# A change to a kernel

A Trainium2 kernel in raw Bass. Each change is traced through the code before it is run; then its result is given, and at the end why.

## The inputs

From the reference program:

~~~python
D_MODEL = 1024
BATCH = 1
SEQ = 512
DEPTH = 1
MEM_LEN = 256
RMS_EPS = 1e-6
SB_HEADS = 16
SB_HEAD_DIM = 64
SB_WIDTH = SB_HEADS * SB_HEAD_DIM
SB_BLOCK = 128
SSM_EXPAND = 2
SSM_INNER = SSM_EXPAND * D_MODEL
SSM_HEAD_DIM = 64
SSM_HEADS = SSM_INNER // SSM_HEAD_DIM
SSM_GROUPS = 4
SSM_STATE = 128
SSM_CONV = 4
SSM_CHUNK = 128
SSM_CONV_DIM = SSM_INNER + 2 * SSM_GROUPS * SSM_STATE
XA_HEADS = 4
XA_HEAD_DIM = D_MODEL // XA_HEADS
FFN_HIDDEN = ((8 * D_MODEL + 767) // 768) * 256
IN_SIZES = (SB_WIDTH, SB_WIDTH, SB_WIDTH, SSM_INNER, SSM_CONV_DIM, SSM_HEADS, D_MODEL, D_MODEL)
IN_WIDTH = 3 * SB_WIDTH + SSM_INNER + SSM_CONV_DIM + SSM_HEADS + 2 * D_MODEL
D_MIX = D_MODEL
ATT_HEADS = 8
ATT_KV_HEADS = 2
ATT_HEAD_DIM = 64
WINDOW = 128
ATT_BLOCK = 128
GLA_HEADS = 4
GLA_DK = 64
GLA_DV = 128
GLA_GATE_RANK = 16
GLA_TAU = 16.0
GLA_CHUNK = 64
PEER_HEADS = 8
PEER_QDIM = 256
N_KEYS = 128
N_EXPERTS = N_KEYS * N_KEYS
PEER_TOPK = 16
PEER_BLOCK = 128
NORM_EPS = 1e-6
def setup_inputs(seed=0):
    out = dict(first_inputs(seed))
    for name, value in second_inputs(seed + 1).items():
        if name != "x":
            out[name + "_2"] = value
    return out
def setup_inputs(seed=0):
    import zlib
    import numpy as np
    out = dict(_drawn_inputs(seed))
    spreads = {}
    factors = {'conv_b': 6.051,
     'g_ssm_norm': 4.271,
     'g_post_mix': 3.417,
     'g_pre_xa': 4.412,
     'g_mem': 2.973,
     'g_post_xa': 4.338,
     'g_pre_ffn': 4.05,
     'g_post_ffn': 5.765,
     'b_ada_2': 7.166,
     'norm1_w_2': 8.0,
     'attn_sinks_2': 35.856,
     'gla_gate_up_2': 2.737,
     'gla_gate_bias_2': 8.0,
     'gla_norm_w_2': 8.0,
     'norm2_w_2': 8.0,
     'peer_wq_2': 7.557,
     'peer_subkeys_2': 7.551,
     'peer_u_2': 8.0,
     'peer_v_2': 7.494,
     'final_norm_w_2': 7.352}
    for name, (base, spread) in spreads.items():
        noise = np.random.default_rng([zlib.crc32(name.encode()), seed]).standard_normal(out[name].shape)
        drawn = base * np.exp(spread * noise) if base else spread * noise
        out[name] = __import__('jax').numpy.asarray(drawn.astype(out[name].dtype))
    for name, factor in factors.items():
        out[name] = (out[name] * factor).astype(out[name].dtype)
    return out
~~~

## The kernel

This version passes the check below. Parts that the changes do not touch are left out, as marked.

~~~python
import numpy as np
import concourse.bass as bass
from concourse import mybir
F32 = mybir.dt.float32
F32R = mybir.dt.float32r
U32 = mybir.dt.uint32
ACT = mybir.ActivationFunctionType
ALU = mybir.AluOpType
AX = mybir.AxisListType.X
P = 128
D = 1024
T = 512
NT = T // P
KD = D // P
MEM = 256
# ... lines 16 to 53 left out
C_IOTA = C_SWA + 2 * P
C_END = C_IOTA + P
def constant_matrices():
    r = np.arange(P)[:, None]
    c = np.arange(P)[None, :]
    parts = [r == c, -(r >= c).astype(np.float32), -np.ones((P, P)), r <= c, r > c, np.ones((P, P))]
    for level in range(LEVELS):
        half = 1 << level
        parts.append((r // (2 * half) == c // (2 * half)) & (r % (2 * half) < half) & (c % (2 * half) >= half))
    parts.append(np.where(c > r, 0.0, -1e30))
    parts.append(np.where(c <= r, 0.0, -1e30))
    parts.append(np.broadcast_to(np.arange(P), (P, P)))
    return np.concatenate([np.asarray(x, np.float32) for x in parts], axis=1)
V_PRE, V_MEM, V_XA, V_FFN, V_N1, V_N2, V_C = (KD * i for i in range(7))
V_SSM = 7 * KD
V_CB = V_SSM + 16
V_CW = V_CB + 24
V_BADA = V_CW + 96
V_GLAN = V_BADA + 48
# ... lines 73 to 78 stand in the diff
        view = w.rearrange("(k p) n -> p k n", p=P)
        first = len(chunks)
        for k0 in range(0, ktiles, WK):
            kn = min(WK, ktiles - k0)
            chunks.append((len(groups), k0, kn, [(view[:, k0:k0 + kn, c0:c1], dst, c1 - c0) for c0, c1, dst in segments]))
        groups.append((name, first, len(chunks) - 1, jobs, evac))
    def plain(name, w, c0, n, ktiles=KD, jobs=4, evac="av"):
        for i in range(n):
            group(f"{name}{i}", w, [(c0 + 512 * i, c0 + 512 * i + 512, 0)], ktiles, jobs, evac)
    def vector_chunks(w, i):
        view = w.rearrange("(k p) n -> p k n", p=P)
        for k0 in range(0, KD, WK):
            chunks.append((None, k0, WK, [(view[:, k0:k0 + WK, 512 * i:512 * i + 512], 0, 512)]))
    w_in, w_in2 = a["w_in"], a["w_in_2"]
    plain("q", w_in, OFF_Q, 2)
    plain("k", w_in, OFF_K, 2)
    plain("v", w_in, OFF_V, 2)
    plain("br", a["w_br_att"], 0, 2)
    plain("ga", w_in, OFF_GA, 2, evac="a")
    plain("xbc", w_in, OFF_XBC, 6, evac="a")
    group("dt", w_in, [(OFF_DT, OFF_DT + P, 0)], jobs=1, evac="a")
    plain("z", w_in, OFF_Z, 4, evac="a")
    plain("gs", w_in, OFF_GS, 2, evac="a")
    plain("bs", a["w_br_ssm"], 0, 2, 16, evac="v")
    plain("mix", a["w_mix_out"], 0, 2, evac="v")
    plain("xk", a["w_xkv"], 0, 2)
    plain("xv", a["w_xkv"], 1024, 2)
    plain("xq", a["w_xq"], 0, 2)
# ... lines 107 to 114 stand in the diff
    group("in2", w_in2, [(OFF2_GK, OFF2_GK + 256, 0), (OFF2_AK + 64, OFF2_AK + 128, 256), (OFF2_AK, OFF2_AK + 64, 320),
                         (OFF2_GLR, OFF2_GLR + 16, 384)])
    group("in3", w_in2, [(OFF2_GG, OFF2_GG + 512, 0)], evac="a")
    group("in4", w_in2, [(OFF2_GV, OFF2_GV + 512, 0)])
    plain("out", a["w_out_2"], 0, 2, evac="v")
    plain("pq", a["peer_wq_2"], 0, 4, evac="a")
    return groups, chunks
def build_program(nc, a, out):
    from contextlib import ExitStack
    GROUPS, CHUNKS = weight_stream(a)
    G = {name: g for g, (name, *_) in enumerate(GROUPS)}
    acc_before = [sum(x[3] for x in GROUPS[:g]) for g in range(len(GROUPS) + 1)]
    act_evacs = [sum("a" in x[4] for x in GROUPS[:g]) for g in range(len(GROUPS) + 1)]
    dve_evacs = [sum("v" in x[4] for x in GROUPS[:g]) for g in range(len(GROUPS) + 1)]
    last_of_group = {x[2]: g for g, x in enumerate(GROUPS)}
    landed_count = [16 * sum(len(CHUNKS[m][3]) for m in range(n % WSLOTS, n + 1, WSLOTS)) for n in range(len(CHUNKS))]
    plain = [c[0] is not None for c in CHUNKS]
    open_chunks_before = [sum(plain[m] and m not in last_of_group for m in range(n)) for n in range(len(CHUNKS) + 1)]
    plain_before = [sum(plain[:n]) for n in range(len(CHUNKS) + 1)]
# ... lines 134 to 139 left out
    with ExitStack() as ctx:
        def sem(name):
            return ctx.enter_context(nc.semaphore(name))
        CONST = 16512
# ... lines 144 to 150 left out
        A = M + 16 * KB
        TT = A + 48 * KB
# ... lines 153 to 155 left out
        vec = at("vec", CONST, 8, [P, V_END])
# ... lines 157 to 172 left out
        smx = stat[:, 64:72]
# ... lines 174 to 229 left out
        mem_n = at("mem_n", TT, 16, [P, 2, D])
        mhi = at("mhi", A, 32, [P, KD, MEM], F32R)
        mlo = at("mlo", A, 40, [P, KD, MEM], F32R)
        kx = at("kx", A, 16, [P, KD, MEM])
        vx = at("vx", A, 24, [P, 2, D])
        qx = at("qx", A, 32, [P, KD, T])
        px = at("px", TT, 16, [P, 2, 4, MEM])
        ptx = at("ptx", TT, 0, [P, 8, T])
# ... lines 238 to 324 left out
        ps = ctx.enter_context(nc.psum_tensor("ps", [P, 8, 512], F32))
        def b4(bank, n=4):
            return ps[:, bank, :].rearrange("p (n c) -> p n c", n=n)
# ... lines 328 to 364 left out
        S = {}
        def s(name):
            if name not in S:
                S[name] = sem(name)
            return S[name]
        def row_count(b, k):
            r = 16 * b + k
            return r % RING, r // RING + 1
        def tile_count(m):
            return m % STREAM, stream_base[m % STREAM] + 16 * (m // STREAM + 1)
        def block_of(kind, t, h):
            return BLOCKS.index((kind, t, h))
        def top_done(t, h):
            return TOP_ORDER.index((t, h)) + 1
        def used(eng, n):
            if n in last_of_group:
                eng.wait_ge(acc_ready, acc_before[last_of_group[n] + 1])
            else:
                eng.wait_ge(w_used, open_chunks_before[n + 1])
        def go_of(c, h):
            return ps[:, 2 * (c // 2) + h % 2, 256 * (c % 2) + P * (h // 2):256 * (c % 2) + P * (h // 2) + P]
        def bank_of(first, k):
            return (4 * (G[first] % 2) + k) % 8
        def part_count(r, half, i):
# ... lines 389 to 394 stand in the diff
            x_tiles = a["x"][0].rearrange("(i p) d -> p i d", p=P)
            for i in range(0, NT, 2):
                sp.dma_start(x_res[:, i:i + 2, :], x_tiles[:, i:i + 2, :]).then_inc(x_landed[i // 2], 16)
            sp.dma_start(cst[:], a["cst"]).then_inc(consts_landed, 16)
            sp.dma_start(vec[:], a["vec"]).then_inc(consts_landed, 16)
            sp.dma_start(row[:, 0:R_END], a["row"].broadcast_to((P, R_END))).then_inc(consts_landed, 16)
            for n in range(NCHUNK):
                _, _, kn, segments = CHUNKS[n]
                if n >= WSLOTS:
                    if plain[n - WSLOTS]:
                        sp.wait_ge(w_lo, plain_before[n - WSLOTS + 1])
                    else:
                        sp.wait_ge(s("vector_used"), vector_before[n - WSLOTS + 1])
                for src, dst, width in segments:
                    sp.dma_start(wraw[:, n % WSLOTS, 0:kn, dst:dst + width], src).then_inc(landed[n % WSLOTS], 16)
            sp.wait_ge(tr_ready, KD * 5)
            for m in range(2 * NKEYS):
                if m < STREAM:
                    sp.wait_ge(w_hi, plain_before[max(range(m, NCHUNK, WSLOTS)) + 1])
# ... lines 414 to 433 left out
        def scalar_program(act):
            steps = [0]
            rounded = [0]
            def link(ins):
                steps[0] += 1
                ins.then_inc(act_step, 1)
                act.wait_ge(act_step, steps[0])
            def round_upto(n_last):
                while rounded[0] <= min(n_last, NCHUNK - 1):
# ... lines 443 to 450 left out
                    act.activation(whi[:, n % WSLOTS, 0:kn, :], wraw[:, n % WSLOTS, 0:kn, :], ACT.Copy).then_inc(w_hi, 1)
            def group(g, jobs, evac):
                round_upto(ahead(GROUPS[g][2]))
                for j in jobs:
                    acc_wait(act, g, j)
                    ins = evac(j, 4 * (g % 2) + j)
                ins.then_inc(act_evac, 1)
            def to_features(dst, base_tile, scale=1.0, n=T):
                return lambda j, bank: act.activation(dst[:, base_tile + j, :], ps[:, bank, 0:n], ACT.Copy, scale=scale)
            def to_tokens(dst, half):
                return lambda j, bank: act.activation(dst[:, j, 512 * half:512 * half + 512], ps[:, bank, :], ACT.Copy)
# ... lines 462 to 498 left out
            def rms_round(r, gain, first):
                for k in range(KD):
                    act.wait_ge(tr_ready, KD * r + k + 1)
                    act.activation(hhi[:, k, :], ps[:, bank_of(first, k), :], ACT.Copy, scale=vec[:, gain + k:gain + k + 1]).then_inc(h_hi, 1)
# ... lines 503 to 511 left out
            for i in range(2):
                group(G[f"q{i}"], (0, 1), to_features(q_t, 4 * i, SB_DIM ** -0.5))
            for i in range(2):
                group(G[f"k{i}"], (0, 1), to_features(k_t, 4 * i))
# ... lines 516 to 518 left out
            def log_part(h):
# ... lines 520 to 526 left out
                link(act.activation(sb_l[:, h % 2, :], sb_l[:, h % 2, :], ACT.Exp, scale=-1.0))
                act.activation(sb_l[:, h % 2, :], sb_l[:, h % 2, :], ACT.Ln, bias=1.0).then_inc(l_ready, 1)
            def weights_part(h):
                zb = 3 * (h % 2)
                act.wait_ge(tail_ready, h + 1)
                act.activation(sb_w[:, h % 2, 0:512], ps[:, zb, :], ACT.Exp)
                act.activation(sb_w[:, h % 2, 512:1024], ps[:, zb + 1, :], ACT.Exp)
                act.activation(sb_w[:, h % 2, 1024:1280], ps[:, zb + 2, 0:256], ACT.Exp).then_inc(w_ready, 1)
            def round_heads(hp):
                act.wait_ge(o_ready, 2 * hp + 2)
                act.activation(ohi[:, hp, :], ps[:, 6 + hp % 2, :], ACT.Copy).then_inc(o_hi, 1)
# ... lines 538 to 545 left out
            for i in range(2):
                group(G[f"br{i}"], (0, 1), to_features(attbr, 4 * i))
            for i in range(2):
                group(G[f"ga{i}"], range(4), lambda j, bank: act.activation(gate_a[:, 4 * i + j, :], ps[:, bank, :], ACT.Sigmoid))
            def silu_tiles(f):
                dst = [xst, xst, xst, xst, b_t, c_t][f]
                for j in range(4):
# ... lines 553 to 555 left out
                    act.activation(dst[:, j, :], cacc[:, j, :], ACT.Silu, bias=vec[:, V_CB + 4 * f + j:V_CB + 4 * f + j + 1]).then_inc(s("xs_ready"), 1)
            def x_tokens(f):
                for j in range(2):
                    act.wait_ge(s("xtr_ready"), 4 * f + j + 1)
                    act.activation(xs[:, :, P * (4 * f + j):P * (4 * f + j + 1)], b4(4 * (G[f"xbc{f}"] % 2) + j), ACT.Copy).then_inc(s("xtok_ready"), 1)
            for f in range(6):
                if f == 0:
                    act.wait_ge(s("merged_done"), 8)
                def copy_raw(j, bank):
                    if f >= 1:
                        act.wait_ge(s("conv_ready"), 4 * f)
                    return act.activation(raw[:, j, 3:515], ps[:, bank, :], ACT.Copy)
# ... lines 568 to 572 left out
                if f == 0:
                    act.activation(csil, vec[:, V_C:V_C + KD], ACT.Silu)
            group(G["dt"], (0,), lambda j, bank: act.activation(dt_t[:, :], ps[:, bank, :], ACT.Copy))
            act.preload_act_table_set("natural_log_exp_and_others")
            act.activation(nega, row[:, R_ALOG:R_ALOG + 32], ACT.Exp).then_inc(s("dt_act"), 1)
            act.wait_ge(s("dt_dve"), 1)
            link(act.activation(dtb[:], dta[:], ACT.Abs))
            link(act.activation(dtb[:], dtb[:], ACT.Exp, scale=-1.0))
            act.activation(dtb[:], dtb[:], ACT.Ln, bias=1.0).then_inc(s("dt_act"), 1)
            act.wait_ge(s("acs_ready"), 1)
            act.activation(eacs[:], b4(5)[:, :, 0:32], ACT.Exp)
            act.activation(ecd[:], b4(5)[:, :, 32:64], ACT.Exp)
            act.activation(dta[:], b4(5)[:, :, 32:64], ACT.Copy).then_inc(s("dt_act"), 1)
            act.wait_ge(s("dt_dve"), 3)
            act.activation(dtb[:], dtb[:], ACT.Exp).then_inc(s("dt_act"), 1)
            act.wait_ge(s("dt_dve"), 4)
            for u in range(16):
# ... lines 590 to 592 left out
                for e in range(8):
                    h = 8 * g + e
                    ins = act.activation(xe[:, u % 2, e, :], xs[:, c, SSM_P * h:SSM_P * h + SSM_P], ACT.Copy, scale=dtw[:, c, h:h + 1])
                ins.then_inc(s("xe_ready"), 1)
                act.wait_ge(s("cb_ready"), u + 1)
                act.activation(btok[:, u % 2, :], ps[:, 4, P:2 * P], ACT.Copy).then_inc(s("btok_ready"), 1)
                act.wait_ge(s("seg_ready"), u + 1)
                act.activation(dec[:, u % 2, 0:4, :], b4(2 * (u % 2)), ACT.Exp)
                act.activation(dec[:, u % 2, 4:8, :], b4(2 * (u % 2) + 1), ACT.Exp).then_inc(s("dec_ready"), 1)
# ... lines 602 to 613 left out
            for n in range(0, 16, 2):
                i, g = n % 4, n // 4
                ysl = xs[:, i, 512 * g:512 * g + 512]
                act.activation(ysl, ysl, ACT.Copy, scale=rstdy[:, n:n + 1]).then_inc(s("ysc_ready"), 1)
            gates_s(1)
            for f in range(16):
                act.wait_ge(s("ytr_ready"), f + 1)
                act.activation(yhi[:, :, P * f:P * f + P], b4((f + 4) % 8), ACT.Copy, scale=vec[:, V_SSM + f:V_SSM + f + 1]).then_inc(s("yhi_ready"), 1)
            for i in range(2):
                round_upto(ahead(GROUPS[G[f"bs{i}"]][2]))
                for k in range(4 * i, 4 * i + 4):
                    act.wait_ge(s("merged_s"), k + 1)
                    act.activation(mix_hi[:, k, :], merged[:, k, :], ACT.Copy).then_inc(o_hi, 1)
            act.dma_start(mem_s[:], a["mem"][0].rearrange("(i p) d -> p i d", p=P)).then_inc(s("vectors_landed"), 16)
            act.wait_ge(s("vectors_landed"), 16)
            for i in range(2):
                if i:
                    act.wait_ge(s("msq_ready"), 1)
                act.activation(mem_n[:, 0, :], mem_s[:, i, :], ACT.Square, accum_out=ssq[:, i:i + 1]).then_inc(s("msq_ready"), 1)
            root(meps[:, 0:2])
            act.dma_start(grow[:], a["g_post_mix"].broadcast_to((P, D))).then_inc(grow_landed, 16)
            act.wait_ge(s("memn_ready"), 2)
            first_parts(1, "mix")
            round_upto(ahead(GROUPS[G["mix1"]][2]))
# ... lines 638 to 653 stand in the diff
            for i in range(2):
                group(G[f"xq{i}"], (0, 1), to_features(qx, 4 * i, XA_DIM ** -0.5))
            for i in range(NT):
                act.wait_ge(s("xmax_ready"), i + 1)
# ... lines 658 to 667 stand in the diff
            act.dma_start(grow[:], a["g_post_xa"].broadcast_to((P, D))).then_inc(grow_landed, 16)
            act.preload_act_table_set("sqrt_and_others")
            first_parts(2, "xo")
            second_parts(2, "xo")
            rms_round(2, V_FFN, "gu0")
            def round_gu(f):
                for j in range(2):
                    act.wait_ge(dve_evac, dve_evacs[G[f"gu{f}"] + 1])
                    act.activation(guhi[:, 2 * f + j, :], gtmp[:, f % 2, j, :], ACT.Copy).then_inc(s("gu_hi"), 1)
            for f in range(11):
                def gate_up(j, bank):
                    if f >= 2:
                        act.wait_ge(s("gu_lo"), 2 * (f - 1))
                    return act.activation(gtmp[:, f % 2, j, :], ps[:, bank, :], ACT.Silu)
                group(G[f"gu{f}"], (0, 1), gate_up)
                round_gu(f)
            act.preload_act_table_set("sqrt_and_others")
            round_upto(ahead(GROUPS[G["dn0"]][2]))
# ... lines 686 to 695 left out
            for k in range(KD):
                act.wait_ge(s("aff_ready"), k + 1)
                act.activation(hhi[:, k, :], haff[:, k, :], ACT.Copy).then_inc(h_hi, 1)
            group(G["in0"], (0, 1), to_features(aq_t, 0, 0.125))
            group(G["in1"], (0, 1), lambda j, bank: act.activation([ak_t, av_t][j][:, :], ps[:, bank, :], ACT.Copy))
            group(G["in2"], (0, 1), to_features(gk_t, 0))
# ... lines 702 to 706 left out
            for t2 in range(2):
                act.activation(neg_la[:, t2, :], ps[:, 4 + t2, :], ACT.Copy, scale=-1.0)
            act.activation(la_t[:, 0, :], ps[:, 4, :], ACT.Abs)
            link(act.activation(la_t[:, 1, :], ps[:, 5, :], ACT.Abs))
            link(act.activation(la_t[:], la_t[:], ACT.Exp, scale=-1.0))
            act.activation(la_t[:], la_t[:], ACT.Ln, bias=1.0).then_inc(s("gla_act"), 1)
            def level_decay(lv):
# ... lines 714 to 716 left out
                act.activation(d[:], d[:], ACT.Exp, scale=-1.0).then_inc(s("gdec_ready"), 1)
            def gla_part(b):
                if b == 0:
                    act.wait_ge(s("bcs_ready"), 8)
                    act.activation(q_in[:], b_cs[:], ACT.Exp).then_inc(s("gla_act"), 1)
                    act.activation(g_dl[:], b_cs[:, :, P - 1::P], ACT.Exp).then_inc(s("gla_act"), 1)
                if b == 1:
                    act.wait_ge(s("bd_ready"), 1)
                    act.activation(k_out[:], k_out[:], ACT.Exp).then_inc(s("gla_act"), 1)
# ... lines 726 to 728 left out
            def sw_exp(b):
# ... lines 730 to 732 left out
                for h in range(SW_HEADS):
                    act.activation(sw[:, h, lo:], sw[:, h, lo:], ACT.Exp, bias=st[:, 8 + h:9 + h], accum_out=st[:, 16 + h:17 + h])
                act.activation(st[:, 24:32], st[:, 24:32], ACT.Exp).then_inc(s("sw_exp"), 1)
            sw_exp(0)
            for b in range(NT):
                if b + 1 < NT:
                    sw_exp(b + 1)
                for n in range(4):
                    if n % 2 == 0:
# ... lines 742 to 745 left out
                        act.activation(sw_pt[:, 4 * n:4 * n + 4, :][:, m, :], b4(4 + n)[:, m, :], ACT.Copy).then_inc(s("sw_pta"), 1)
                act.wait_ge(s("sw_o"), b + 1)
                act.activation(hhi[:, 0:4, P * b:P * b + P], b4(4), ACT.Copy).then_inc(s("sw_ohi"), 1)
                gla_part(b)
            for c in range(NT):
                act.wait_ge(s("ktr_ready"), c + 1)
                act.activation(k_tok[:, c, :], ps[:, 4 + c, 0:256], ACT.Copy).then_inc(s("ktok_ready"), 1)
# ... lines 753 to 763 left out
            for c in range(NT):
                act.wait_ge(s("gotr_ready"), c + 1)
                act.activation(hhi[:, 4:8, P * c:P * c + P], b4(c), ACT.Copy, scale=go_gain).then_inc(s("go_hi"), 1)
# ... lines 767 to 773 left out
            for k in range(KD):
                act.wait_ge(s("aff_ready"), KD + k + 1)
                act.activation(hhi[:, k, :].rearrange("p (a t) -> p a t", a=2), haff2[:, :, k, :], ACT.Copy).then_inc(h_hi, 1)
# ... lines 777 to 779 left out
            def query_tiles(i):
                return lambda j, bank: act.activation(pq_t[:, i % 2, j, :], ps[:, bank, :], ACT.Copy)
            for i in range(4):
                group(G[f"pq{i}"], range(4), query_tiles(i))
                if i == 0:
                    for n in range(2):
                        act.wait_ge(tr_ready, KD * 5 + 2 * n + 1)
                        act.activation(h2_s[:, n, 0:512], ps[:, 4 * (1 - G["pq0"] % 2) + 2 * n, :], ACT.Copy)
                        act.wait_ge(tr_ready, KD * 5 + 2 * n + 2)
                        act.activation(h2_s[:, n, 512:1024], ps[:, 4 * (1 - G["pq0"] % 2) + 2 * n + 1, :], ACT.Copy).then_inc(s("h2_ready"), 1)
# ... lines 790 to 793 left out
                act.activation(sc0[:, 2 * i:2 * i + 2, :, :].rearrange("p a b c -> p (a b c)"), ps[:, b0, :], ACT.Copy).then_inc(s("sc_ready"), 1)
                for t in range(1, NT):
                    ins = act.activation(stg[:, i % 2, t - 1, :], ps[:, b0 + t, :], ACT.Copy)
# ... lines 797 to 799 left out
            def row_gelu(t, h):
                act.wait_ge(s("head_done"), top_done(t, h))
                act.activation(gates_g[:, t, TOPK * h:TOPK * h + TOPK], gates_g[:, t, TOPK * h:TOPK * h + TOPK], ACT.Exp,
# ... lines 803 to 805 left out
            for n in range(NKEYS):
# ... lines 807 to 814 left out
                if n == 112:
                    act.wait_ge(s("head_done"), top_done(3, PEER_HEADS - 1))
                    act.activation(gates_d[:], gates_d[:], ACT.Exp).then_inc(s("gates_exp"), 1)
            act.wait_ge(s("slots_tr"), 1)
            act.activation(slot_t[:].rearrange("p a t -> p (a t)"), ps[:, 2:4, :].rearrange("p a b -> p (a b)")[:, 0:3 * ND], ACT.Copy).then_inc(s("slots_ready"), 1)
            act.wait_ge(s("slots_ready"), 1)
            link(act.activation(slot_n[:], slot_t[:, 0:2, :], ACT.Copy, scale=-1.0))
            for b in range(ND // 4):
# ... lines 823 to 828 left out
                for m in HOT_ACT:
                    c = 4 * b + m
                    ins = act.activation(hot1[:, b % 2, m, :], hot1[:, b % 2, m, :], ACT.Relu, bias=slot_t[:, 0, c:c + 1], scale=slot_n[:, 0, c:c + 1])
# ... lines 832 to 841 left out
        def gpsimd_program(pool):
            rests = [0]
            def rest_upto(n_last):
                while rests[0] <= min(n_last, NCHUNK - 1):
# ... lines 846 to 851 left out
                    pool.tensor_tensor(wlo[:, n % WSLOTS, 0:kn, :], wraw[:, n % WSLOTS, 0:kn, :],
                                       whi[:, n % WSLOTS, 0:kn, :].bitcast(F32), ALU.subtract).then_inc(w_lo, 1)
# ... lines 854 to 900 left out
            after("mix1")
# ... lines 902 to 957 left out
        def tensor_program(pe):
            def transpose(dst, src):
                return pe.transpose(dst, src, ident)
            def evacuated(name):
                g = G[name]
                pe.wait_ge(act_evac, act_evacs[g + 1])
                pe.wait_ge(dve_evac, dve_evacs[g + 1])
# ... lines 965 to 1049 left out
            evacuated("v1")
# ... lines 1051 to 1107 left out
            evacuated("dt")
# ... lines 1109 to 1113 left out
            pe.matmul(b4(5)[:, :, 0:32], cst[:, C_LE:C_LE + P], adt[:], start=True, stop=True)
            pe.matmul(b4(5)[:, :, 32:64], cst[:, C_ONE:C_ONE + P], adt[:], start=True, stop=True).then_inc(s("acs_ready"), 1)
# ... lines 1116 to 1152 left out
            evacuated("gs0")
            for f in range(16):
                if f == 4:
                    evacuated("gs1")
                if f >= 8:
                    pe.wait_ge(s("yhi_ready"), f - 7)
                    pe.wait_ge(s("ylo_ready"), f - 7)
                for i in range(NT):
                    ins = transpose(ps[:, (f + 4) % 8, P * i:P * i + P], xs[:, i, P * f:P * f + P])
                ins.then_inc(s("ytr_ready"), 1)
            def y_halves(n):
                pe.wait_ge(s("yhi_ready"), max(12, 2 * n + 2))
                pe.wait_ge(s("ylo_ready"), max(12, 2 * n + 2))
            def mix_halves(n):
                pe.wait_ge(o_hi, 8 + 2 * n + 2)
                pe.wait_ge(o_lo, 8 + 2 * n + 2)
            for i in range(2):
                features(G[f"bs{i}"], lambda k: yhi[:, :, P * k:P * k + P], lambda k: ylo[:, k, :], before=y_halves)
# ... lines 1171 to 1181 stand in the diff
            for i in range(2):
                g = G[f"xv{i}"]
                def pick(j, slot, kk, k):
                    t, c = slice(P * (j // 2), P * (j // 2) + P), slice(256 * (j % 2), 256 * (j % 2) + 256)
                    return mhi[:, k, t], mlo[:, k, t], whi[:, slot, kk, c], wlo[:, slot, kk, c], ps[:, 4 * (g % 2) + j, 0:256]
                project(g, pick)
            evacuated("xv1")
            transpose_normed(1, "xq0")
            for i in range(2):
# ... lines 1191 to 1213 stand in the diff
            pe.wait_ge(s("pt_dve"), 4)
            for d in range(KD):
                h = d // 2
                for mt in range(2):
                    ins = pe.matmul(ps[:, d, :], vx[:, mt, P * d:P * d + P], ptx[:, 2 * h + mt, :], start=mt == 0, stop=mt == 1)
                ins.then_inc(s("ox_ready"), 1)
            pe.wait_ge(o_hi, 16 + KD)
            pe.wait_ge(o_lo, 16 + KD)
            for i in range(2):
                tokens(G[f"xo{i}"], ohi, olo, tile_by_tile=i == 1)
            transpose_normed(2, "gu0", "xo")
            leads = [0]
            def modulation(bank):
                i = leads[0]
                leads[0] += 1
                pe.wait_ge(s("vector_used"), 4 * (i + 1))
                for c in range(4):
                    ins = pe.matmul(ps[:, bank, 4 * (i // 11) + c:4 * (i // 11) + c + 1], mod_acc[:, i % 2, P * c:P * c + P], cst[:, C_ONE:C_ONE + 1], start=True, stop=True)
# ... lines 1232 to 1247 left out
            evacuated("in3")
# ... lines 1249 to 1255 left out
            evacuated("in4")
# ... lines 1257 to 1359 left out
            def sub_scores(i):
                evacuated(f"pq{i}")
# ... lines 1362 to 1368 left out
            for i in range(4):
# ... lines 1370 to 1374 left out
                if i == 0:
                    evacuated("out1")
# ... lines 1377 to 1413 left out
        def vector_program(v):
            steps = [0]
            def link(ins):
                steps[0] += 1
                ins.then_inc(dve_step, 1)
                v.wait_ge(dve_step, steps[0])
            def col(base, k):
                return vec[:, base + k:base + k + 1]
            def group(g, jobs, evac):
                for j in jobs:
                    acc_wait(v, g, j)
                    ins = evac(j, 4 * (g % 2) + j)
                ins.then_inc(dve_evac, 1)
            def to_features(dst, base_tile, scale=None, n=T):
                def evac(j, bank):
                    if scale is None:
                        return v.tensor_copy(dst[:, base_tile + j, :], ps[:, bank, 0:n])
                    return v.tensor_scalar(dst[:, base_tile + j, :], ps[:, bank, 0:n], scale, None, ALU.mult)
                return evac
# ... lines 1433 to 1447 left out
            def newton(root, mid, y, t, dst, i):
# ... lines 1449 to 1453 left out
                link(v.scalar_tensor_tensor(dst[:, c], t[:, c], 3.0, y[:, c], ALU.subtract, ALU.mult))
# ... lines 1455 to 1489 left out
            def rms_rest(r, gain, first):
                for k in range(KD):
# ... lines 1492 to 1494 left out
                    v.scalar_tensor_tensor(hlo[:, k, :], ps[:, bank_of(first, k), :], col(gain, k), hhi[:, k, :].bitcast(F32), ALU.mult, ALU.subtract).then_inc(h_ready, 1)
            def affine(r, mod, first, dst, low):
                for k in range(KD + 1):
# ... lines 1498 to 1501 left out
                    if k:
# ... lines 1503 to 1505 left out
                        v.tensor_tensor(low(hlo[:, k - 1, :]), dst(k - 1), low(hhi[:, k - 1, :]).bitcast(F32), ALU.subtract).then_inc(h_ready, 1)
# ... lines 1507 to 1515 left out
            for i in range(2):
                group(G[f"q{i}"], (2, 3), to_features(q_t, 4 * i, SB_DIM ** -0.5))
            for i in range(2):
                group(G[f"k{i}"], (2, 3), to_features(k_t, 4 * i))
# ... lines 1520 to 1529 left out
            def rest_heads(hp):
                v.wait_ge(o_hi, hp + 1)
                v.tensor_tensor(olo[:, hp, :], ps[:, 6 + hp % 2, :], ohi[:, hp, :].bitcast(F32), ALU.subtract).then_inc(o_lo, 1)
# ... lines 1533 to 1539 left out
            for i in range(2):
                group(G[f"br{i}"], (2, 3), to_features(attbr, 4 * i))
# ... lines 1542 to 1549 left out
            def x_tokens(f):
                for j in range(2, 4):
                    v.wait_ge(s("xtr_ready"), 4 * f + j + 1)
                    v.tensor_copy(xs[:, :, P * (4 * f + j):P * (4 * f + j + 1)], b4(4 * (G[f"xbc{f}"] % 2) + j)).then_inc(s("xtok_ready"), 1)
            for f in range(6):
# ... lines 1555 to 1559 left out
                for tap in range(4):
                    for j in range(4):
                        w = col(V_CW, 24 * tap + 4 * f + j)
# ... lines 1563 to 1571 left out
            v.tensor_tensor(dta[:], b4(6)[:, :, 0:32], row[:, R_DTB:R_DTB + 32].unsqueeze(1).to_broadcast([P, NT, 32]), ALU.add).then_inc(s("dt_dve"), 1)
# ... lines 1573 to 1578 left out
            v.tensor_tensor(dtb[:], dta[:], b4(5)[:, :, 0:32], ALU.subtract).then_inc(s("dt_dve"), 1)
# ... lines 1580 to 1625 left out
            for f in range(16):
                v.wait_ge(s("yhi_ready"), f + 1)
                v.scalar_tensor_tensor(ylo[:, f, :].rearrange("p (i t) -> p i t", i=NT), b4((f + 4) % 8), col(V_SSM, f), yhi[:, :, P * f:P * f + P].bitcast(F32),
                                       ALU.mult, ALU.subtract).then_inc(s("ylo_ready"), 1)
            def merged_low(k):
                v.wait_ge(o_hi, 8 + k + 1)
                v.tensor_tensor(olo[:, k, :], merged[:, k, :], mix_hi[:, k, :].bitcast(F32), ALU.subtract).then_inc(o_lo, 1)
            v.wait_ge(act_evac, act_evacs[G["gs1"] + 1])
            for i in range(2):
                g = G[f"bs{i}"]
                for j in range(4):
                    k = 4 * i + j
                    acc_wait(v, g, j)
                    ins = v.tensor_tensor(gate_s[:, k, :], gate_s[:, k, :], ps[:, 4 * (g % 2) + j, :], ALU.mult)
                    if j < 3:
                        link(ins)
                    else:
                        ins.then_inc(dve_evac, 1)
                        v.wait_ge(dve_evac, dve_evacs[g + 1])
                    v.tensor_tensor(merged[:, k, :], merged[:, k, :], gate_s[:, k, :], ALU.add).then_inc(s("merged_s"), 1)
                    if j:
                        merged_low(k - 1)
                merged_low(4 * i + 3)
            v.wait_ge(s("msq_ready"), 2)
            inverse_root(rstd[:, 0:2], meps[:, 0:2], ssq[:, 0:2], D)
            for i in range(2):
                v.tensor_scalar(mem_n[:, i, :], mem_s[:, i, :], rstd[:, i:i + 1], None, ALU.mult).then_inc(s("memn_ready"), 1)
            u_first(1, "mix")
            for i in range(NT):
# ... lines 1655 to 1669 stand in the diff
            for i in range(2):
                group(G[f"xq{i}"], (2, 3), to_features(qx, 4 * i, XA_DIM ** -0.5))
            def xa_max(i):
                p4 = slice(4 * (i % 2), 4 * (i % 2) + 4)
# ... lines 1674 to 1680 stand in the diff
                if i + 1 < NT:
                    xa_max(i + 1)
                p4 = slice(4 * (i % 2), 4 * (i % 2) + 4)
                v.wait_ge(s("pexp_ready"), 4 * (i + 1))
# ... lines 1685 to 1691 stand in the diff
            norm_tiles(2, "xo")
            rms_rest(2, V_FFN, "gu0")
            def modulation_sum(i):
                if i >= 2:
                    v.wait_ge(s("mod_mm"), i - 1)
                acc = mod_acc[:, i % 2, :]
                for n in vector_order[4 * i:4 * i + 4]:
                    k0 = CHUNKS[n][1]
                    v.wait_ge(landed[n % WSLOTS], landed_count[n])
                    for kk in range(WK):
                        if k0 + kk == 0:
                            ins = v.tensor_scalar(acc, wraw[:, n % WSLOTS, kk, :], csil[:, 0:1], None, ALU.mult)
                        else:
                            ins = v.scalar_tensor_tensor(acc, wraw[:, n % WSLOTS, kk, :], csil[:, k0 + kk:k0 + kk + 1], acc, ALU.mult, ALU.add)
                        if kk == 0:
                            link(ins)
                    ins.then_inc(s("vector_used"), 1)
                    v.wait_ge(s("vector_used"), vector_before[n + 1])
            def modulation_out(i, name):
                v.wait_ge(s("mod_mm"), i + 1)
# ... lines 1712 to 1720 stand in the diff
                v.wait_ge(act_evac, act_evacs[g + 1])
                group(g, (2, 3), lambda j, bank: v.tensor_tensor(gtmp[:, f % 2, j - 2, :], gtmp[:, f % 2, j - 2, :], ps[:, bank, :], ALU.mult))
                for j in range(2):
                    v.wait_ge(s("gu_hi"), 2 * f + j + 1)
                    v.tensor_tensor(gulo[:, 2 * f + j, :], gtmp[:, f % 2, j, :], guhi[:, 2 * f + j, :].bitcast(F32), ALU.subtract).then_inc(s("gu_lo"), 1)
            def finish_modulation():
                v.wait_ge(s("mod_mm"), 12)
                v.tensor_copy(modc[:, 40:48], ps[:, 4 * (G["dn0"] % 2) + 3, 0:8]).then_inc(s("mod_out"), 2)
                v.wait_ge(s("mod_out"), 12)
                v.tensor_tensor(modc, modc, vec[:, V_BADA:V_BADA + 48], ALU.add).then_inc(s("mod_out"), 1)
                v.wait_ge(s("mod_out"), 13)
                for mod, gain in enumerate((V_N1, V_N2)):
                    mc = modc[:, 24 * mod + 8:24 * mod + 16]
                    link(v.scalar_tensor_tensor(mc, mc, 1.0, vec[:, gain:gain + 8], ALU.add, ALU.mult))
            finish_modulation()
            norm_tiles(3, "dn")
            affine(3, 0, "in0", lambda k: haff[:, k, :], lambda view: view)
            group(G["in0"], (2, 3), to_features(aq_t, 0, 0.125))
            group(G["in1"], (2, 3), to_features(gq_t, -2, 0.125))
# ... lines 1740 to 1742 left out
            v.tensor_scalar(go_gain, col(V_GLAN, 0), -0.5, None, ALU.mult)
            v.wait_ge(s("avtr_ready"), 1)
            v.tensor_copy(av_s[:], b4(6)).then_inc(s("av_ready"), 1)
            def sw_max(b):
# ... lines 1747 to 1757 left out
                link(v.tensor_reduce(st[:, 0:8], sw[:, :, lo:], AX, ALU.max))
                link(v.tensor_tensor(st[:, 0:8], st[:, 0:8], row[:, R_SINK:R_SINK + 8], ALU.max))
                v.tensor_scalar(st[:, 8:16], st[:, 0:8], -1.0, None, ALU.mult)
                v.tensor_tensor(st[:, 24:32], row[:, R_SINK:R_SINK + 8], st[:, 0:8], ALU.subtract).then_inc(s("sw_max"), 1)
            def level_difference(lv):
                half = 1 << lv
                view = b_cs[:].rearrange("p a (n l) -> p (a n) l", l=2 * half)
                v.tensor_tensor(gl_ds[lv % 2][:].rearrange("p a (n l) -> p (a n) l", l=2 * half), view,
                                view[:, :, half - 1:half].to_broadcast([P, T // half, 2 * half]), ALU.subtract).then_inc(s("gd_ready"), 1)
# ... lines 1767 to 1778 left out
            def chunk_decays():
                b_chunks = b_cs[:].rearrange("p a (c l) -> p (a c) l", c=NT)
                v.tensor_tensor(k_out[:].rearrange("p a (c l) -> p (a c) l", c=NT), b_chunks[:, :, P - 1:P].to_broadcast([P, 8, P]), b_chunks, ALU.subtract).then_inc(s("bd_ready"), 1)
# ... lines 1782 to 1784 left out
            for b in range(NT):
# ... lines 1786 to 1797 left out
                for n in (1, 3):
                    v.wait_ge(s("sw_tr"), 4 * b + n + 1)
                    m = slice(1, 4, 2) if b == 0 else slice(0, 4)
                    v.tensor_copy(sw_pt[:, 4 * n:4 * n + 4, :][:, m, :], b4(4 + n)[:, m, :]).then_inc(s("sw_ptd"), 1)
# ... lines 1802 to 1804 left out
                v.tensor_tensor(hlo[:, 0:4, P * b:P * b + P], b4(4), hhi[:, 0:4, P * b:P * b + P].bitcast(F32), ALU.subtract).then_inc(s("sw_olo"), 1)
            def level_masks(lv):
                mask = cst[:, C_GLA + P * lv:C_GLA + P * lv + P] if lv < LEVELS else ident
                for h in range(GLA_HEADS):
                    v.wait_ge(s("att_ready"), 4 * lv + h + 1)
                    if lv == 0:
                        ins = v.tensor_tensor(gl_a[:, h], b4(h), mask.unsqueeze(1).to_broadcast([P, NT, P]), ALU.mult)
                    else:
                        v.wait_ge(s("att_masked"), 4 * (lv - 1) + h + 1)
                        ins = v.copy_predicated(gl_a[:, h], mask.bitcast(U32).unsqueeze(1).to_broadcast([P, NT, P]), b4(h))
# ... lines 1815 to 1841 left out
            def go_scaled(c):
# ... lines 1843 to 1848 left out
                link(v.scalar_tensor_tensor(go_rstd[:, c, :], t, 3.0, y, ALU.subtract, ALU.mult))
# ... lines 1850 to 1859 left out
            for c in range(NT):
                v.wait_ge(s("go_hi"), c + 1)
                v.scalar_tensor_tensor(hlo[:, 4:8, P * c:P * c + P], b4(c), go_gain, hhi[:, 4:8, P * c:P * c + P].bitcast(F32), ALU.mult, ALU.subtract).then_inc(s("go_lo"), 1)
# ... lines 1863 to 1881 left out
            def top_keys(t, h, between=lambda: None):
# ... lines 1883 to 1928 left out
                if t in GATHERED:
                    link(v.tensor_reduce(pick_f[:], onehot[:], AX, ALU.add))
                    link(v.scalar_tensor_tensor(expf[:], pick_f[:, 0, :], float(NKEYS), pick_f[:, 1, :], ALU.mult, ALU.add))
                    v.tensor_copy(expert[:, t, c], expf[:])
                    link(v.tensor_scalar(gates_g[:, t, c], bv[:], bv[:, 0:1], None, ALU.subtract))
                else:
                    v.tensor_reduce(pick_d[:, t - 2, :, c], onehot[:], AX, ALU.add)
                    link(v.tensor_scalar(gates_d[:, t - 2, c], bv[:], bv[:, 0:1], None, ALU.subtract))
# ... lines 1937 to 1962 left out
            def scale_gates():
                gd = gates_d[:].rearrange("p t (h k) -> p (t h) k", k=TOPK)
                v.wait_ge(s("gates_exp"), 1)
                link(v.tensor_reduce(gsum_d[:], gd, AX, ALU.add))
# ... lines 1967 to 2038 left out
def lay_out(inputs):
# ... lines 2040 to 2043 left out
    arrays = {
        "x": i["x"], "mem": i["mem"], "w_in": i["w_in"][0], "w_br_att": i["w_br_att"][0], "w_br_ssm": i["w_br_ssm"][0],
        "w_mix_out": i["w_mix_out"][0], "w_xq": i["w_xq"][0], "w_xkv": i["w_xkv"][0], "w_xo": i["w_xo"][0],
        "w_gu": i["w_gu"][0], "w_down": i["w_down"][0], "w_ada_2": i["w_ada_2"][0], "w_in_2": i["w_in_2"][0],
# ... lines 2048 to 2054 left out
        "vec": np.concatenate([cols(i["g_pre_mix"][0]), cols(i["g_mem"][0]), cols(i["g_pre_xa"][0]), cols(i["g_pre_ffn"][0]),
# ... lines 2056 to 2071 left out
~~~

## The check

Each version is built for the chip and then run in the instruction-level simulator with its race detector on. The run must end, and the outputs must be finite and agree with the reference within bounds. A version can fail by a data race, a semaphore race, a deadlock, NaN or inf, wrong values, a read of memory that it has not written, or a refusal by the build. The simulator fills memory that was never written with NaN and refuses most reads of bytes that still belong to an earlier tile.

## Change 1, to the kernel above

~~~diff
--- before.py
+++ after.py
@@ -73,6 +73,7 @@
 V_END = V_GLAN + 1
 R_DTB, R_ALOG, R_DSK, R_SINK = 0, 32, 64, 96
 R_END = 104
+VECTORS = [(i,) for i in range(4)] + [(4, 5)] + [(i,) for i in range(6, 12)]
 def weight_stream(a):
     groups, chunks = [], []
     def group(name, w, segments, ktiles=KD, jobs=4, evac="av"):
@@ -107,8 +108,8 @@
     plain("xo", a["w_xo"], 0, 2, evac="v")
     for i in range(11):
         group(f"gu{i}", a["w_gu"], [(256 * i, 256 * i + 256, 0), (FFN + 256 * i, FFN + 256 * i + 256, 256)])
-        vector_chunks(a["w_ada_2"], i)
-    vector_chunks(a["w_ada_2"], 11)
+        for n in VECTORS[i]:
+            vector_chunks(a["w_ada_2"], n)
     plain("dn", a["w_down"], 0, 2, KF, evac="v")
     group("in0", w_in2, [(OFF2_AQ, OFF2_AQ + 512, 0)])
     group("in1", w_in2, [(OFF2_AK, OFF2_AK + 512, 0)])
@@ -389,6 +390,8 @@
             return 2 * NT * (r - 1) + NT * half + i + 1
         def acc_wait(eng, g, j):
             eng.wait_ge(acc_ready, acc_before[g] + j + 1)
+        def mem_t(k):
+            return ps[:, 4 * (G["mix0"] % 2) + k // 2, MEM * (k % 2):MEM * (k % 2) + MEM]
         block = ctx.enter_context(nc.Block())
         NCHUNK = len(CHUNKS)
         def sync_program(sp):
@@ -638,16 +641,16 @@
             for i in range(NT):
                 part_square(1, "mix", 1, i)
             for k in range(KD):
-                act.wait_ge(s("mtr_ready"), k + 1)
-                act.activation(mhi[:, k, :], ps[:, k, 0:MEM], ACT.Copy, scale=vec[:, V_MEM + k:V_MEM + k + 1]).then_inc(s("m_hi"), 1)
+                act.wait_ge(s("mtr_ready"), k // 2 + 1)
+                act.activation(mhi[:, k, :], mem_t(k), ACT.Copy, scale=vec[:, V_MEM + k:V_MEM + k + 1]).then_inc(s("m_hi"), 1)
             for i in range(NT):
                 u_root_of(i)
+            group(G["xk0"], (0, 1), to_features(kx, 0, n=MEM))
             for i in range(NT):
                 x_square(1, i)
+            group(G["xk1"], (0, 1), to_features(kx, 4, n=MEM))
             for i in range(NT):
                 x_root_of(i)
-            for i in range(2):
-                group(G[f"xk{i}"], (0, 1), to_features(kx, 4 * i, n=MEM))
             for i in range(2):
                 group(G[f"xv{i}"], (0, 1), lambda j, bank: act.activation(vx[:, j // 2, 512 * i + 256 * (j % 2):512 * i + 256 * (j % 2) + 256], ps[:, bank, 0:256], ACT.Copy))
             rms_round(1, V_XA, "xq0")
@@ -658,10 +661,10 @@
                 if i >= 2:
                     act.wait_ge(s("ptr_ready"), 2 * (i - 1))
                 for h in range(XA_HEADS):
-                    act.activation(px[:, i % 2, h, :], ps[:, 2 * (i % 2) + h // 2, 256 * (h % 2):256 * (h % 2) + 256], ACT.Exp,
+                    act.activation(px[:, i % 2, h, :], ps[:, 2 * (i % 3) + h // 2, 256 * (h % 2):256 * (h % 2) + 256], ACT.Exp,
                                    bias=snm[:, 4 * (i % 2) + h:4 * (i % 2) + h + 1], accum_out=ssum[:, 4 * (i % 2) + h:4 * (i % 2) + h + 1]).then_inc(s("pexp_ready"), 1)
                 act.wait_ge(s("ptr_ready"), 2 * i + 1)
-                act.activation(ptx[:, 0:4, P * i:P * i + P], b4(4 + 2 * (i % 2)), ACT.Copy).then_inc(s("pt_act"), 1)
+                act.activation(ptx[:, 0:4, P * i:P * i + P], b4(6), ACT.Copy).then_inc(s("pt_act"), 1)
             for d in range(0, KD):
                 act.wait_ge(s("ox_ready"), d + 1)
                 act.activation(ohi[:, d, :], ps[:, d, :], ACT.Copy).then_inc(o_hi, 1)
@@ -1171,11 +1174,12 @@
             for i in range(2):
                 tokens(G[f"mix{i}"], mix_hi, olo, before=mix_halves)
             pe.wait_ge(s("memn_ready"), 2)
-            evacuated("mix1")
+            evacuated("mix0")
             for k in range(KD):
                 for i in range(2):
-                    ins = transpose(ps[:, k, P * i:P * i + P], mem_n[:, i, P * k:P * k + P])
-                ins.then_inc(s("mtr_ready"), 1)
+                    ins = transpose(mem_t(k)[:, P * i:P * i + P], mem_n[:, i, P * k:P * k + P])
+                if k % 2:
+                    ins.then_inc(s("mtr_ready"), 1)
             pe.wait_ge(s("m_lo"), KD)
             for i in range(2):
                 features(G[f"xk{i}"], lambda k: mhi[:, k, :], lambda k: mlo[:, k, :], n=MEM)
@@ -1191,23 +1195,25 @@
                 features(G[f"xq{i}"], hh, hl, fresh=None if i else 1)
             evacuated("xq1")
             def xa_scores(i):
-                if i >= 2:
-                    pe.wait_ge(s("pexp_ready"), 4 * (i - 1))
+                if i >= 3:
+                    pe.wait_ge(s("pexp_ready"), 4 * (i - 2))
                 for h in range(XA_HEADS):
                     for d in range(2):
-                        ins = pe.matmul(ps[:, 2 * (i % 2) + h // 2, 256 * (h % 2):256 * (h % 2) + 256],
+                        ins = pe.matmul(ps[:, 2 * (i % 3) + h // 2, 256 * (h % 2):256 * (h % 2) + 256],
                                         qx[:, 2 * h + d, P * i:P * i + P], kx[:, 2 * h + d, :], start=d == 0, stop=d == 1)
                 ins.then_inc(s("xs_mm"), 1)
-            xa_scores(0)
+            for i in range(3):
+                xa_scores(i)
             for i in range(NT):
-                if i + 1 < NT:
-                    xa_scores(i + 1)
+                if i == 1:
+                    xa_scores(3)
                 pe.wait_ge(s("px_ready"), i + 1)
-                if i >= 2:
-                    pe.wait_ge(s("pt_act"), i - 1)
-                    pe.wait_ge(s("pt_dve"), i - 1)
+                if i:
+                    pe.wait_ge(s("pt_act"), i)
                 for n in range(8):
-                    ins = transpose(ps[:, 4 + 2 * (i % 2) + n // 4, P * (n % 4):P * (n % 4) + P], px[:, i % 2, n // 2, P * (n % 2):P * (n % 2) + P])
+                    if i and n == 4:
+                        pe.wait_ge(s("pt_dve"), i)
+                    ins = transpose(ps[:, 6 + n // 4, P * (n % 4):P * (n % 4) + P], px[:, i % 2, n // 2, P * (n % 2):P * (n % 2) + P])
                     if n % 4 == 3:
                         ins.then_inc(s("ptr_ready"), 1)
             pe.wait_ge(s("pt_act"), 4)
@@ -1655,15 +1661,15 @@
                 u_second(1, "mix", i)
             for k in range(KD):
                 v.wait_ge(s("m_hi"), k + 1)
-                v.scalar_tensor_tensor(mlo[:, k, :], ps[:, k, 0:MEM], col(V_MEM, k), mhi[:, k, :].bitcast(F32), ALU.mult, ALU.subtract).then_inc(s("m_lo"), 1)
+                v.scalar_tensor_tensor(mlo[:, k, :], mem_t(k), col(V_MEM, k), mhi[:, k, :].bitcast(F32), ALU.mult, ALU.subtract).then_inc(s("m_lo"), 1)
             for i in range(NT):
                 u_added(1, i)
+            group(G["xk0"], (2, 3), to_features(kx, 0, n=MEM))
             for i in range(NT):
                 x_middle(1, i)
+            group(G["xk1"], (2, 3), to_features(kx, 4, n=MEM))
             for i in range(NT):
                 x_scaled(1, i)
-            for i in range(2):
-                group(G[f"xk{i}"], (2, 3), to_features(kx, 4 * i, n=MEM))
             for i in range(2):
                 group(G[f"xv{i}"], (2, 3), lambda j, bank: v.tensor_copy(vx[:, j // 2, 512 * i + 256 * (j % 2):512 * i + 256 * (j % 2) + 256], ps[:, bank, 0:256]))
             rms_rest(1, V_XA, "xq0")
@@ -1674,7 +1680,7 @@
                 v.wait_ge(s("xs_mm"), i + 1)
                 if i >= 2:
                     v.wait_ge(s("pexp_ready"), 4 * (i - 1))
-                link(v.tensor_reduce(smx[:, p4], ps[:, 2 * (i % 2):2 * (i % 2) + 2, :].rearrange("p b (h m) -> p (b h) m", h=2), AX, ALU.max))
+                link(v.tensor_reduce(smx[:, p4], ps[:, 2 * (i % 3):2 * (i % 3) + 2, :].rearrange("p b (h m) -> p (b h) m", h=2), AX, ALU.max))
                 v.tensor_scalar(snm[:, p4], smx[:, p4], -1.0, None, ALU.mult).then_inc(s("xmax_ready"), 1)
             xa_max(0)
             for i in range(NT):
@@ -1685,7 +1691,7 @@
                 link(v.reciprocal(srec[:, p4], ssum[:, p4]))
                 v.tensor_tensor(px[:, i % 2], px[:, i % 2], srec[:, p4].unsqueeze(2).to_broadcast([P, XA_HEADS, MEM]), ALU.mult).then_inc(s("px_ready"), 1)
                 v.wait_ge(s("ptr_ready"), 2 * i + 2)
-                v.tensor_copy(ptx[:, 4:8, P * i:P * i + P], b4(5 + 2 * (i % 2))).then_inc(s("pt_dve"), 1)
+                v.tensor_copy(ptx[:, 4:8, P * i:P * i + P], b4(7)).then_inc(s("pt_dve"), 1)
             for d in range(KD):
                 v.wait_ge(o_hi, 16 + d + 1)
                 v.tensor_tensor(olo[:, d, :], ps[:, d, :], ohi[:, d, :].bitcast(F32), ALU.subtract).then_inc(o_lo, 1)
@@ -1712,9 +1718,8 @@
                 v.tensor_copy(modc[:, 4 * i:4 * i + 4], ps[:, 4 * (G[name] % 2) + 3, 0:4]).then_inc(s("mod_out"), 1)
             for f in range(11):
                 g = G[f"gu{f}"]
-                modulation_sum(f)
-                if f == 10:
-                    modulation_sum(11)
+                for n in VECTORS[f]:
+                    modulation_sum(n)
                 if f < 10:
                     acc_wait(v, g, 3)
                     modulation_out(f, f"gu{f + 1}")
~~~

### Trace

1. The hunks, in order.
 - `VECTORS`: 11 entries; entry 4 is `(4, 5)`, entry 10 is `(11,)`. `weight_stream` emits vector chunks in that order.
 - `mem_t(k)`: bank `4 * (G["mix0"] % 2) + k // 2`, columns `MEM * (k % 2)` onward.
 - ACT memory part: waits `mtr_ready` at `k // 2 + 1`; xk0 moves before `x_square`, xk1 before `x_root_of`.
 - ACT attention: scores from banks `2 * (i % 3)` and the next, transposes from bank 6.
 - PE memory part: `evacuated("mix0")`, two `k` per bank, four increments of `mtr_ready`.
 - PE attention: three score pairs in flight, transposes in banks 6 and 7.
 - DVE: `mem_t(k)` in the `mlo` operation, xk moves, `i % 3`, bank 7, and `for n in VECTORS[f]`.

2. Do the modulation sums keep their counts? Entries 0 to 3 give sums 0 to 3, f=4 gives 4 and 5, f=5 gives 6, f=10 gives 11. That is 12 sums and 48 increments of `vector_used`. Sum i still takes `vector_order[4 * i:4 * i + 4]`, and each PE lead waits `4 * (i + 1)`.

3. Can a sum wait for a later lead? `modulation_sum(5)` at f=4 waits `mod_mm` at 4; by its first line, `modulation_out(3)` at f=3 had already waited for 4. Sum 6 at f=5 needs 5, met by `modulation_out(4)`. Sum 11 at f=10 needs 10, met by `modulation_out(9)`. `mod_acc[:, 0]` is rewritten by sum 6 only after lead 4 has read it. `mod_out` is still 10, then 12, then 13. These counts hold.

4. Can the eight vector chunks before gu5 stall the stream? SP needs `w_lo` for the gu4 chunks and `vector_used` for the vector chunks. The wait of sum 5 on `mod_mm` is already met, so DVE consumes each chunk as it lands. ACT waiting for a later plain chunk does not hold DVE at that point. `ahead`, `WSLOTS` and the placement of leads in the gu groups are left out, so whether PE lead 4 stands before the first gu5 weight use is not visible.

5. Which banks do the memory transposes use? mix0 and mix1 are neighbouring groups of opposite parity, then xk0 has mix0's parity. If mix0's base is B, k=0 and 1 use bank B, k=2 and 3 use B+1, k=6 and 7 use B+3. Each transpose block is 128 columns, and k=1 covers columns 256 to 511. Each bank is 2048 bytes exactly. Both operands of each transpose are fp32, and the source `mem_n` is ready by `memn_ready` at 2.

6. Is dropping `evacuated("mix1")` safe? The transposes touch only mix0 banks. The first writer of mix1's banks afterwards is xk1, behind `pe.wait_ge(s("m_lo"), KD)`. DVE runs all `u_second(1, "mix", i)` before the eight `m_lo` operations, and ACT runs its half-one `part_square` calls before `m_hi`. The DVE and ACT queues are strict FIFO, so the `m_lo` wait covers mix1. Whether ACT's half-zero reads finish before mix0's DVE evacuation sits in omitted lines.

7. `mtr_ready` next. PE increments after k=1, 3, 5, 7. ACT at k=0 and 1 waits 1, at k=2 and 3 waits 2, at k=6 and 7 waits 4. Thus PE has finished a bank before ACT reads it, and every column has been written.

8. What separates ACT and DVE within one bank? ACT executes k=0 from bank B, columns 0 to 255, with `.then_inc(s("m_hi"), 1)`. Its next instruction is k=1 from bank B, columns 256 to 511, and its only wait is `mtr_ready` at 1, already true. DVE waits `m_hi` at 1, then reads `mem_t(0)` in bank B, all 128 partitions. Nothing orders that DVE read with ACT's k=1 read. The former `ps[:, k, 0:MEM]` put k=1 in another bank.

9. Does disjointness of the columns close it? The Trainium skill's PSUM page says two engines on one bank and quadrant at once raise `PSUM_COLLISION`, ScalarE read against VectorE read included, even at disjoint columns. The columns 0 to 255 and 256 to 511 therefore do not help. DVE might start late behind `u_second`, but no wait forces it to start after ACT's k=1; equally at k=2/3, 4/5 and 6/7. For k=7 ACT waits only `mtr_ready` at 4, while DVE may read k=6 after `m_hi` at 7. This is an unordered bank conflict; the bytes themselves are only read.

10. xk0 reuses banks B to B+3. PE waits `m_lo` at 8, and each `m_lo` follows its `m_hi`, so both readers are finished. No fault.

11. Does the interleaving of xk with residual work cycle? ACT: roots, xk0, squares, xk1, x roots. DVE: added, xk0, middle, xk1, scaled. The names suggest squares need `u_added`, middle needs squares, roots need middle, and scaled needs roots; each producer stands earlier in its own queue, and PE needs only rounded weights and evacuations. This order makes progress. `kx` occupies A+16 to A+24 KiB and now gets written earlier. ACT's xk0 write is no longer behind `u_added`; the addresses of the `u` buffers and scratch are omitted, so no overlap can be shown.

12. Score banks: i=0 uses 0 and 1, i=1 uses 2 and 3, i=2 uses 4 and 5, i=3 uses 0 and 1 again. `xa_scores(3)` waits `pexp_ready` at 4, so all four exponentials of i=0 have read their banks, and DVE's maximum came earlier through `xmax_ready`. The first scores follow `evacuated("xq1")`.

13. Transposes: at i=1, bank 6 waits `pt_act` at 1 and bank 7 waits `pt_dve` at 1 at n=4. At i=3 both wait 3. ACT takes bank 6 after `ptr_ready` at 2i+1, DVE bank 7 after 2i+2. For i=2, ACT waits `ptr_ready` at 2 before overwriting `px[:, 0]`. PE at i=1 issues scores 3 before waiting `px_ready` at 2; its `pexp_ready` at 4 was met because `px_ready` at 1 followed it. The final products wait for 4 and 4. This part neither races nor deadlocks.

14. Weighing: values, counts and the attention pipeline hold in the printed lines. The exposed place is `mem_t`, where the paired wait protects PE against ACT but not ACT against DVE. The expected first failure is the bank conflict between ACT's k=1 copy and DVE's k=0 `mlo` operation. The doubt is whether the detector counts two reads at different columns as a conflict; otherwise the version would likely pass, subject to the unseen buffers.

Verdict before the run: it fails with a data race (chance of passing: 42 in 100).

### Result

The version failed with a data race.

~~~text
PsumBankConflict: PSUM bank conflict (core 0): DVE READ(ps) and the earlier Activation READ(ps) both use PSUM bank 4, partitions 0-31, and nothing orders them: the earlier instruction is Activation instruction #610 and engine DVE is only synchronized with Activation instructions through #609.
Prior Instruction I-18866 : ACT Activation wait:S[mtr_ready]>=1 out=[dt.float32r@mhi_103_set+256:[[2048, 128], [1, 256]]] in=[dt.float32@ps_set+2304:[[4096, 128], [1, 256]], 0, dt.float32@vec_50_set+9:[[241, 128], [1, 1]], 0] func=ActivationFunctionType.Copy  update:S[m_hi]++1
Current Instruction I-13282 : DVE TensorScalarPtr wait:S[m_hi]>=1 out=[dt.float32r@mlo_104_set:[[2048, 128], [1, 256]]] in=[dt.float32@ps_set+2048:[[4096, 128], [1, 256]], dt.float32@vec_50_set+8:[[241, 128], [1, 1]], dt.float32@mhi_103_set:[[2048, 128], [1, 256]]] op0=AluOpType.mult reverse0=False op1=AluOpType.subtract reverse1=False apply_transpose=False is_tensor_scalar_addr=False is_scalar_tensor_tensor=True is_tensor_tensor_scan=False negate_second_output=False  update:S[m_lo]++1
~~~

## Trying a fix

Steps 8 and 9 already found it: ACT #610 is the k=1 copy from bank 4 (`ps` offset 2304), and DVE's k=0 `mlo` operation (offset 2048) waits only `m_hi>=1`, so it knows ACT through #609. DVE must wait for both copies of a bank, at every pair.

~~~diff
--- before.py
+++ after.py
@@ -1661,5 +1661,5 @@
                 u_second(1, "mix", i)
             for k in range(KD):
-                v.wait_ge(s("m_hi"), k + 1)
+                v.wait_ge(s("m_hi"), 2 * (k // 2) + 2)
                 v.scalar_tensor_tensor(mlo[:, k, :], mem_t(k), col(V_MEM, k), mhi[:, k, :].bitcast(F32), ALU.mult, ALU.subtract).then_inc(s("m_lo"), 1)
             for i in range(NT):
~~~

The waits become 2, 2, 4, 4, 6, 6, 8, 8, so ACT has left a bank before DVE reads either half. ACT needs no `m_lo` in this loop and makes all eight increments, so no cycle arises and PE still gets its eight. The risk is a second fault hidden behind this one: the earlier `kx` write over left-out scratch buffers, or the doubled vector chunks before gu5. The printed attention counts hold, so passing is more likely than not. Chance of passing: 77 in 100.

The patched version passed the check.

The run confirms the pairwise wait in the simulator; the patched version was not run on a chip. The patch cures the fault. It changes the even values of `k` only, since an odd `k` still waits for `k + 1`. It gives up DVE's start on an even `k` beside ACT's next copy, which was the conflict itself, and keeps the whole change. The worries about `kx` and the chunks before gu5 rested on left-out lines; no failure came from them.

## Why change 1 failed

Two engines may not use one PSUM bank and quadrant together unless something orders them, reads against reads and disjoint columns included; the Trainium skill's PSUM page and the message agree on this. Before the change `ps[:, k, 0:MEM]` gave each `k` its own bank, so a wait per `k` sufficed. On a chip, overlapping accesses raise `PSUM_COLLISION` and colliding reads mostly return wrong data. Whether these two overlap on a chip was not tested.

The trace in hindsight. The forecast of the trace was right, and steps 8 and 9 decided it. The result settles the doubt in step 14: the checker does count two reads at different columns of one bank. Steps 4, 6 and 11 rested partly on left-out lines (`ahead`, lead placement, half-zero reads, buffer addresses). The patched version keeps all of that and passed the check, so no fault appeared there in simulation.

To carry over. When a change packs two tiles into one PSUM bank that two engines read in a chain, recount each per-tile wait per bank: any two accesses by different engines to the same bank and quadrant must be ordered one way or the other, even at other columns. Here DVE waits for both of ACT's copies of a bank; a wait in ACT before its second copy, for DVE's operation on the first, would order that pair too.
